# A change to a kernel

A Trainium2 kernel in raw Bass. Each change is traced through the code before it is run; then its result is given, and at the end why.

## The inputs

From the reference program:

~~~python
D_MODEL = 2048
BATCH = 1
SEQ = 512
DEPTH = 1
DEC_BATCH = 8
DEC_SEQ = 8
PAST_LEN = 512
PAGE_SIZE = 128
N_HEADS = 8
HEAD_DIM = 128
D_ATT = N_HEADS * HEAD_DIM
N_KV_HEADS = 2
GROUP = N_HEADS // N_KV_HEADS
IDX_HEADS = 16
IDX_DIM = 64
TOPK_MAX = 256
D_CONV = 1024
CONV_WIDTH = 31
N_META = 16
Q_BLOCK = 128
N_BRANCH = 2
DEEPNORM_ALPHA = (2.0 * DEPTH) ** 0.25
DEEPNORM_BETA = (8.0 * DEPTH) ** -0.25
LN_EPS = 1e-5
NEG = -1e30
IN_SPLITS = (D_ATT, N_KV_HEADS * HEAD_DIM, N_KV_HEADS * HEAD_DIM, IDX_HEADS * IDX_DIM, IDX_DIM,
             IDX_HEADS, D_ATT, 2 * D_CONV, D_CONV, N_BRANCH * D_MODEL)
D_IN = sum(IN_SPLITS)
kernel_name = 'dsa_conformer_gated_hybrid_step'
_drawn_inputs = setup_inputs
def setup_inputs(seed: int = 0) -> dict:
    key = jax.random.key(seed)
    ks = jax.random.split(key, 24)
    n_pages = PAST_LEN // PAGE_SIZE
    n_used = DEC_BATCH * n_pages
    n_phys = (n_used * 5 + 3) // 4
    f32 = jnp.float32
    nrm = lambda k, s: jax.random.normal(k, s, f32)
    page_table = jax.random.permutation(ks[6], n_phys)[:n_used].reshape(DEC_BATCH, n_pages).astype(jnp.int32)
    return {
        'x_prompt': nrm(ks[0], (BATCH, SEQ, D_MODEL)),
        'x_sample': nrm(ks[1], (DEC_BATCH, DEC_SEQ, D_MODEL)),
        'cache_k': nrm(ks[2], (n_phys, PAGE_SIZE, N_KV_HEADS, HEAD_DIM)),
        'cache_v': nrm(ks[3], (n_phys, PAGE_SIZE, N_KV_HEADS, HEAD_DIM)),
        'cache_idx_k': nrm(ks[4], (n_phys, PAGE_SIZE, IDX_DIM)),
        'state_conv': 0.5 * nrm(ks[5], (DEC_BATCH, CONV_WIDTH - 1, D_CONV)),
        'page_table': page_table,
        'meta_tokens': nrm(ks[7], (N_META, D_MODEL)),
        'w_in': nrm(ks[8], (D_MODEL, D_IN)) * D_MODEL ** -0.5,
        'ln_idx_g': 1.0 + 0.05 * nrm(ks[9], (IDX_DIM,)),
        'ln_idx_b': 0.02 * nrm(ks[10], (IDX_DIM,)),
        'w_dw': nrm(ks[11], (CONV_WIDTH, D_CONV)) * CONV_WIDTH ** -0.5,
        'b_dw': 0.02 * nrm(ks[12], (D_CONV,)),
        'ln_conv_g': 1.0 + 0.05 * nrm(ks[13], (D_CONV,)),
        'ln_conv_b': 0.02 * nrm(ks[14], (D_CONV,)),
        'w_att_out': nrm(ks[15], (D_ATT, D_MODEL)) * (D_ATT ** -0.5 * DEEPNORM_BETA),
        'w_conv_out': nrm(ks[16], (D_CONV, D_MODEL)) * (D_CONV ** -0.5 * DEEPNORM_BETA),
        'w_o': nrm(ks[17], (D_MODEL, D_MODEL)) * (D_MODEL ** -0.5 * DEEPNORM_BETA),
        'ln_post_g': 1.0 + 0.05 * nrm(ks[18], (D_MODEL,)),
        'ln_post_b': 0.02 * nrm(ks[19], (D_MODEL,)),
    }
def setup_inputs(seed=0):
    import zlib
    import numpy as np
    out = dict(_drawn_inputs(seed))
    spreads = {}
    factors = {'b_dw': 8.0, 'ln_conv_g': 8.0, 'ln_conv_b': 47.727, 'ln_post_b': 2.917, 'cache_k': 2.939}
    for name, (base, spread) in spreads.items():
        noise = np.random.default_rng([zlib.crc32(name.encode()), seed]).standard_normal(out[name].shape)
        drawn = base * np.exp(spread * noise) if base else spread * noise
        out[name] = __import__('jax').numpy.asarray(drawn.astype(out[name].dtype))
    for name, factor in factors.items():
        out[name] = (out[name] * factor).astype(out[name].dtype)
    return out
~~~

## The kernel

This version passes the check below. Parts that the changes do not touch are left out, as marked.

~~~python
from contextlib import ExitStack
import concourse.bass as bass
import numpy as np
from concourse import mybir
F32 = mybir.dt.float32
F32R = mybir.dt.float32r
I32 = mybir.dt.int32
ALU = mybir.AluOpType
ACT = mybir.ActivationFunctionType
AX_X = mybir.AxisListType.X
ds = bass.ds
P = 128
# ... lines 13 to 15 left out
LP = SEQ + META
DB = 8
DS = 8
PAST = 512
PAGES = PAST // P
HEADS, DH, KVH = 8, 128, 2
GROUP = HEADS // KVH
# ... lines 23 to 28 left out
TOK = LP + DB * DS
# ... lines 30 to 37 left out
TILES = 5
ROWS = [P, P, P, P, TOK - 4 * P]
LAST = LP - 4 * P
LS = PAST + DS
CUT = dict(q=0, kv=1024, iq=1536, ik=2560, za=2640, ga=3664, gb=4688, zc=5712, gt=6736)
MASKED = -3.0e38
TAKEN = -3.4e38
BETWEEN = -3.2e38
FAR = -1.0e32
PAD = 8
TOP_P = min(256, SEQ // 4)
TOP_S = min(256, LS // 4)
EXT = TAIL + LP
UW = EXT + DB * (TAIL + DS)
N_KV, N_IK, N_IQ, N_Q, N_GT, N_ZA, N_CU, N_Z2, N_G2, N_BR, N_WO = 0, 4, 5, 13, 21, 45, 47, 71, 77, 85, 101
CHUNKS = 8
CU_STEP = 3
N_TAIL = N_G2 - 2
ZA_FIRST = N_CU - N_ZA
N_END = 117
# ... lines 58 to 64 stand in the diff
    c[:, C_ID:C_ID + P] = np.eye(P)
    c[:, C_TRI:C_TRI + P] = np.where(p[None, :] > p[:, None], MASKED, 0.0)
    c[:, C_DIV:C_DIV + DS] = (p[:, None] % DS) == np.arange(DS)[None, :]
    c[:, C_DIV2:C_DIV2 + LAST] = (p[:, None] % LAST) == np.arange(LAST)[None, :]
    for g in range(KVH):
        c[:, C_SLOPE + g] = 2.0 ** -(1.0 + g * GROUP + (p // DS) % GROUP)
    c[:, C_SLOPE + KVH] = 2.0 ** -(1.0 + p // LAST)
    c[:, C_PAD:C_PAD + PAD] = -MASKED
    c[LAST:, C_PAD + PAD - (TOP_S - TOP_P):C_PAD + PAD] = MASKED
    new = np.zeros((P, META), np.float32)
    for r in range(ROWS[4]):
        seen = r + 1 if r < LAST else (r - LAST) % DS + 1
        new[r, seen:] = MASKED
    c[:, C_NEW:C_NEW + META] = new
    e = np.zeros((P, E_END), np.float32)
    k = np.arange(LP)
    e[:, E_DIST:E_DIST + LP] = k[None, :] - p[:, None]
# ... lines 82 to 92 stand in the diff
        return "za", n - N_ZA
    if n >= N_Z2:
        return "zc", n - N_Z2 + ZA_FIRST
    j, part = divmod(n - N_CU, CU_STEP)
    if part < 2:
        return ("ga", "gb")[part], j
    return ("za", j + ZA_FIRST) if j + ZA_FIRST < CHUNKS else ("zc", j + ZA_FIRST - CHUNKS)
def landed_after():
    total, out = [0, 0], []
    for n in range(N_END):
        total[n % 2] += 32 if N_BR <= n < N_WO else 16
        out.append(total[n % 2])
    return out
LANDED = landed_after()
def build(nc, x_prompt, x_sample, cache_k, cache_v, cache_idx_k, state_conv, page_table,
          w_in, ln_idx_g, ln_idx_b, w_dw, b_dw, ln_conv_g, ln_conv_b, w_att_out, w_conv_out, w_o,
          ln_post_g, ln_post_b, x_turned, consts, consts2,
          y_prompt, y_sample, k_prompt, v_prompt, idx_k_prompt, conv_prompt,
# ... lines 111 to 116 stand in the diff
    XB = KC * TOK * 4
    xhi = at("xhi", [P, KC, TOK], F32R, 0)
    xlo = at("xlo", [P, KC, TOK], F32R, XB)
    y = at("y", [P, TILES, D], F32, 0)
    post_g = at("post_g", [P, D], F32, TILES * D * 4)
    post_b = at("post_b", [P, D], F32, (TILES + 1) * D * 4)
    w_extra = at("w_extra", [P, 2, D], F32R, (TILES + 2) * D * 4)
    W0 = 2 * XB
    BL = KC * P * 4
    raw = at("raw", [P, 2, KC * P], F32, W0)
    whi = at("whi", [P, 2, KC * P], F32R, W0 + 2 * BL)
    wlo = at("wlo", [P, 2, KC * P], F32R, W0 + 4 * BL)
    B0 = W0 + 6 * BL
    HB = 8 * TOK * 4
    xn = at("xn", [P, KC, TOK], F32, B0)
    qT = at("qT", [P, 8, TOK], F32, B0)
    iqT = at("iqT", [P, 8, TOK], F32, B0 + HB)
# ... lines 134 to 140 stand in the diff
    idx_gb = at("idx_gb", [P, 2, IDIM], F32, B0 + 17408)
    R0 = B0 + 2 * HB
    kT = at("kT", [P, KVH, TOK], F32, R0)
    ik_new = at("ik_new", [P, DB * DS], F32, R0 + 4736)
    iq_last = at("iq_last", [P, IH // 2 * LAST], F32, R0 + 5248)
    w_last = at("w_last", [P, 2, ROWS[4]], F32, R0 + 5760)
    kv = at("kv", [P, TILES, 2 * KVH * DH], F32, R0 + 7104)
    v_new = at("v_new", [DS, DB // 2, KVH * DH], F32, R0 + 7104)
    scores_s = at("scores_s", [P, KVH, LP], F32, R0 + 13120)
    S0 = R0 + 17344
    bias_w = [P, 2 * P, 3 * P, 4 * P, PAD + LP]
    bias_at = [0, P, 3 * P, 6 * P, 10 * P]
    bias = at("bias", [P, sum(bias_w)], F32, S0)
    vT = at("vT", [P, KVH, TOK], F32, S0)
    scores = at("scores", [P, 2, LP], F32, S0 + 7264)
    ikiw = at("ikiw", [P, TILES, IDIM + IH], F32, S0 + 11488)
    tmp_gate = at("tmp_gate", [P, 2, OUTW], F32, S0 + 7264)
    pT = at("pT", [P, GROUP, 4 * P], F32, S0 + 12000)
    bias_s = at("bias_s", [P, LP], F32, S0 + 2048)
    ikiwT = at("ikiwT", [IDIM + IH, TOK], F32, S0 + 17184)
    ikT2 = at("ikT2", [P, LP], F32, S0 + 15136)
    w_sel = at("w_sel", [P, DB, ROWS[4]], F32, S0 + 17248)
    o_rows = at("o_rows", [P, KVH * DH], F32, R0 + 13120)
    q_last = at("q_last", [P, HEADS * LAST], F32, R0 + 4736)
    iq_new = at("iq_new", [P, DB // 2, 2, IH // 2 * DS], F32, S0 + 13088)
    q_new = at("q_new", [P, KVH, DB, GROUP * DS], F32, S0)
# ... lines 167 to 171 left out
    mixed = at("mixed", [P, KC, 2 * OUTW], F32R, B0)
# ... lines 173 to 175 left out
    both_gates = at("both_gates", [P, KC, 2 * OUTW], F32, B0)
    gate0, gate1 = both_gates[:, :, 0:OUTW], both_gates[:, :, OUTW:]
    M0 = B0 + 2 * XB
# ... lines 179 to 183 left out
    ik_norm = at("ik_norm", [P, TILES, 2, IDIM], F32, M0 + 3488)
    few = at("few", [P, 2, LAST + DB // 2 * DS], F32, M0 + 3488 + 4096)
    probs = at("probs", [P, GROUP, 4 * P], F32, M0 + 3488)
    probs_last = at("probs_last", [P, LP], F32, M0 + 3488)
    kTs = at("kTs", [P, DB // 2, PAST], F32, M0 + 3488)
# ... lines 189 to 193 left out
    yst = at("yst", [P, TILES, 24], F32, M0 + 3488 + 4736)
# ... lines 195 to 210 left out
    with ExitStack() as ctx:
        ps_t = ctx.enter_context(nc.psum_tensor("ps", [P, 8 * 512], F32))
        ps = ps_t[:, :].rearrange("p (b n) -> p b n", b=8)
        def sem(name):
            return ctx.enter_context(nc.semaphore(name))
# ... lines 216 to 221 left out
        consts2_here = sem("consts2_here")
# ... lines 223 to 260 left out
        bias_ready = sem("bias_ready")
        gate_stored = [sem("gate_stored0"), sem("gate_stored1")]
        logits_out = sem("logits_out")
        max_ready = sem("max_ready")
        exp_ready = sem("exp_ready")
        probs_ready = sem("probs_ready")
        pT_out = sem("pT_out")
        pT_ready = sem("pT_ready")
        o_out = sem("o_out")
        o_taken = sem("o_taken")
        q_last_ready = sem("q_last_ready")
        last_logits = sem("last_logits")
        last_max = sem("last_max")
        last_exp = sem("last_exp")
        last_probs = sem("last_probs")
        last_pT_out = sem("last_pT_out")
# ... lines 277 to 284 stand in the diff
        s_logits = sem("s_logits")
        s_max = sem("s_max")
        s_exp = sem("s_exp")
        s_probs = sem("s_probs")
        s_pT_out = sem("s_pT_out")
        s_pT_ready = sem("s_pT_ready")
        s_o_out = sem("s_o_out")
        s_o_rows = sem("s_o_rows")
        s_o_turned = sem("s_o_turned")
        s_o_taken = sem("s_o_taken")
        za_used = sem("za_used")
        state_here = sem("state_here")
        state_out = sem("state_out")
        state_taken = sem("state_taken")
        conv_done = sem("conv_done")
        conv_summed = sem("conv_summed")
# ... lines 301 to 341 left out
        groups = [(i, h0, nh) for i, nh in ((0, 8), (1, 8), (2, 4), (3, 4)) for h0 in range(0, HEADS, nh)]
        GROUPS = len(groups)
        S_LAST, O_LAST = GROUPS, GROUPS + 1
        S_NEW = [GROUPS + 2 + k for k in range(4)]
        O_NEW = [GROUPS + 4, GROUPS + 6]
# ... lines 347 to 361 left out
        def few_cols(v):
            return slice(0, LAST) if v < 2 else slice(LAST + DS * (v // 2 - 1), LAST + DS * (v // 2))
# ... lines 364 to 366 left out
        def y_parts(i):
            return 2 if i < TILES - 1 else 4
# ... lines 369 to 378 left out
        def _(sp):
# ... lines 380 to 421 left out
            for r, v in enumerate((ln_idx_g, ln_idx_b)):
                sp.dma_start(idx_gb[:, r, :], v.rearrange("(o c) -> o c", o=1).broadcast_to([P, IDIM])
# ... lines 424 to 436 left out
            sp.dma_start(iw_dram[:, :], ikiw[0:ROWS[4], 4, IDIM:]).then_inc(iw_stored, 16)
            sp.wait_ge(iw_stored, 16)
            for h in range(IH):
                p0 = 64 * (h % 2) + DS * (h // 2)
                sp.dma_start(wcol[p0:p0 + DS, :], iw_dram[LAST:ROWS[4], h:h + 1].rearrange("(b t) o -> t (b o)", t=DS),
                             allow_slow_non_contiguous=True).then_inc(wcol_here, 16)
            for j in range(IH // 2):
                sp.dma_start(wcol_last[LAST * j:LAST * (j + 1), :], iw_dram[0:LAST, 2 * j:2 * j + 2]
                             ).then_inc(wcol_here, 16)
            load_tile(N_Q, CUT["q"], N_Q % 2)
            sp.wait_ge(kv_ready, TILES)
# ... lines 448 to 452 left out
            for c, o, s in ((0, k_prompt, k_sample), (1, v_prompt, v_sample)):
                sp.dma_start(o[0, 4 * P:LP].rearrange("t g d -> t (g d)"),
                             kv[0:LAST, 4, 256 * c:256 * c + 256]).then_inc(stored, 16)
                sp.dma_start(s.rearrange("b t g d -> (b t) (g d)"),
                             kv[LAST:ROWS[4], 4, 256 * c:256 * c + 256]).then_inc(stored, 16)
                stores[0] += 2
            kv_stores = stores[0]
            sp.wait_ge(ik_ready, TILES)
            for t in range(4):
                sp.dma_start(idx_k_prompt[0, t * P:(t + 1) * P, :], ik_norm[:, t, 0, :]).then_inc(idx_stored, 16)
            sp.dma_start(idx_k_prompt[0, 4 * P:LP, :], ik_norm[0:LAST, 4, 0, :]).then_inc(idx_stored, 16)
            sp.dma_start(idx_k_sample.rearrange("b t d -> (b t) d"), ik_norm[LAST:ROWS[4], 4, 0, :]
                         ).then_inc(idx_stored, 16)
            for q in (1, 2):
                load_tile(N_Q + q, CUT["q"] + q * P, (N_Q + q) % 2)
            sp.wait_ge(idx_out, HEAD_UNITS)
            sp.wait_ge(iq_new_ready, IH // 2)
            for p in range(DB // 2):
                load_idx(2 * p)
# ... lines 472 to 478 stand in the diff
            def load_v(half, some=range(4)):
                for b in some:
                    for n in range(PAGES):
                        v = page(4 * half + b, n)
                        sp.dma_start(vpage[:, b, n, :], cache_v[ds(v, 1)].rearrange("a t g d -> (a t) (g d)")
                                     ).then_inc(vpage_here, 16)
            def load_k(k, some=range(4)):
                half, g = divmod(k, KVH)
                for b4 in some:
                    for n in range(PAGES):
                        v = page(4 * half + b4, n)
                        sp.dma_start(kTs[:, b4, n * P:(n + 1) * P],
                                     cache_k[ds(v, 1), g].rearrange("a d t -> (a d) t")).then_inc(kTs_here, 16)
            def load_v_new(half):
                sp.dma_start(v_new[:, :, :], v_sample[4 * half:4 * half + 4].rearrange("b t g d -> t b (g d)")
# ... lines 494 to 499 left out
            sp.wait_ge(bias_ready, TILES)
# ... lines 501 to 560 left out
            for v, dst in ((ln_post_g, post_g), (ln_post_b, post_b)):
                sp.dma_start(dst[:, :], v.rearrange("(o c) -> o c", o=1).broadcast_to([P, D])).then_inc(post_here, 16)
# ... lines 563 to 582 left out
            def link(ins):
                steps[0] += 1
                ins.then_inc(pool_step, 1)
                pool.wait_ge(pool_step, steps[0])
# ... lines 587 to 661 left out
        def _(act):
# ... lines 663 to 725 left out
            nc.scalar.activation(ikiw[0:ROWS[4], 4, :], ps[0:ROWS[4], 5, 320:400], ACT.Copy).then_inc(ikiw_ready, 1)
# ... lines 727 to 731 left out
            for t in range(TILES):
                act.wait_ge(kv_out, t + 1)
                nc.scalar.activation(kv[0:ROWS[t], t, :], ps[0:ROWS[t], KV_BANKS[t], :], ACT.Copy).then_inc(kv_ready, 1)
# ... lines 735 to 739 left out
            nc.scalar.activation(ikT2[:, 512:LP], ps[:, 4, 0:LAST], ACT.Copy)
            nc.scalar.activation(ik_new[:, :], ps[:, 4, LAST:80], ACT.Copy).then_inc(turned_taken, 1)
# ... lines 742 to 748 left out
            for q in range(8):
# ... lines 750 to 754 left out
                if q == 1:
                    act.wait_ge(few_out, 1)
                    nc.scalar.activation(few[:, :, :], ps[:, 6:8, 0:LAST + DB // 2 * DS], ACT.Relu, scale=scale
# ... lines 758 to 765 left out
                if q == PROD_PAIRS + 1:
                    act.wait_ge(sums_out, PRODS)
                    s4 = bias[0:ROWS[4], bias_at[4] + PAD:]
                    nc.scalar.activation(s4[:, 0:512], ps[0:ROWS[4], 6, :], ACT.Copy).then_inc(last_scored, 1)
                    nc.scalar.activation(s4[:, 512:], ps[0:ROWS[4], 7, P:P + LAST], ACT.Copy).then_inc(last_scored, 1)
# ... lines 771 to 778 left out
            def before_pair(s):
                if 1 <= s <= GROUPS:
                    i, h0, nh = groups[s - 1]
                    if s >= 2:
                        act.wait_ge(o_out, s - 1)
                    for k in range(4):
                        act.wait_ge(pT_out, 4 * (s - 1) + k + 1)
                        if nh == 8:
                            src, dst = [a.rearrange("p (u t) -> p u t", u=2)[:, :, 0:(i + 1) * P]
                                        for a in (ps[:, 4 + k, :], pT[:, k, :])]
                        else:
                            src, dst = [a[:, 0:(i + 1) * P] for a in (ps[:, 4 + k, :], pT[:, k, :])]
                        nc.scalar.activation(dst, src, ACT.Copy).then_inc(pT_ready, 1)
                if s == O_LAST:
                    act.wait_ge(last_pT_out, 1)
                    nc.scalar.activation(pT[:, 0, :], ps[:, 5, :], ACT.Copy)
                    nc.scalar.activation(pT[0:LAST, 1, 0:P], ps[0:LAST, 6, 0:P], ACT.Copy).then_inc(last_pT_ready, 1)
                if s in O_NEW:
                    half = O_NEW.index(s)
                    for g in range(KVH):
# ... lines 799 to 804 stand in the diff
                    for j, (h, count, k, off) in enumerate(units(s)):
                        act.wait_ge(max_ready, count + 1)
                        nc.scalar.activation(probs[:, k, off:off + n], probs[:, k, off:off + n], ACT.Exp,
                                             bias=neg_max[:, j:j + 1], accum_out=exp_sum[:, j:j + 1]
                                             ).then_inc(exp_ready, 1)
                if s == S_LAST:
                    act.wait_ge(last_max, 1)
                    nc.scalar.activation(probs_last[:, :], probs_last[:, :], ACT.Exp, bias=neg_max[:, 0:1],
                                         accum_out=exp_sum[:, 0:1]).then_inc(last_exp, 1)
                if s in (S_NEW[1], S_NEW[3]):
                    half = S_NEW.index(s) // 2
                    for g in range(KVH):
                        act.wait_ge(s_max, 2 * half + g + 1)
                        nc.scalar.activation(scores_s[:, g, 0:LS], scores_s[:, g, 0:LS], ACT.Exp,
                                             bias=neg_max[:, g:g + 1], accum_out=exp_sum[:, g:g + 1]).then_inc(s_exp, 1)
            for s in range(PAIRS):
                before_pair(s)
                for b in range(2):
                    n = N_GT + 2 * s + b
# ... lines 824 to 829 stand in the diff
            split_hi(N_ZA + 1, (N_ZA + 1) % 2, LANDED[N_ZA + 1])
            for t in gate_stored:
                act.wait_ge(t, 16 * PAIRS)
            act.wait_ge(s_o_out, 2)
            def take_za(j, b):
                s = j % 2
                if j >= 2:
                    act.wait_ge(za_used, j - 1)
                nc.scalar.activation(flat(tmp_lin, s), tile_ps(b), ACT.Copy, scale=0.5)
                nc.scalar.activation(flat(tmp_tanh, s), tile_ps(b), ACT.Tanh, scale=0.5).then_inc(tile_taken, 1)
            def take_ga(j, b):
                if j == 0:
                    act.wait_ge(state_taken, 4)
                row = U[:, j, :]
                nc.scalar.activation(row[:, TAIL:TAIL + HALF], ps[:, 2 * b, 0:HALF], ACT.Copy, scale=0.5)
# ... lines 845 to 876 left out
            def normed(j):
# ... lines 878 to 881 left out
                nc.scalar.activation(tmp_lin[:, b, META:LP], U[:, j, TAIL + META:EXT], ACT.Identity,
                                     scale=half_g[:, j:j + 1], bias=half_b[:, j:j + 1])
                nc.scalar.activation(tmp_lin[:, b, LP:TOK].rearrange("p (b t) -> p b t", b=DB),
                                     sample_cols(U, j)[:, :, TAIL:], ACT.Identity,
                                     scale=half_g[:, j:j + 1], bias=half_b[:, j:j + 1]).then_inc(lin_ready, 1)
# ... lines 887 to 926 left out
            for r in range(16):
# ... lines 928 to 940 left out
                if r == 1:
                    act.wait_ge(y_here, 16 * TILES)
# ... lines 943 to 950 left out
        def _(dve):
            steps = [0]
            def link(ins):
                steps[0] += 1
                ins.then_inc(dve_step, 1)
                dve.wait_ge(dve_step, steps[0])
# ... lines 957 to 965 left out
            for t in range(TILES):
                r = ROWS[t]
# ... lines 968 to 973 left out
            for t in range(TILES):
                r = ROWS[t]
# ... lines 976 to 984 left out
            def sc(i):
                rows = P if i < 4 else ROWS[4]
                return bias[0:rows, bias_at[i]:bias_at[i] + bias_w[i]]
            def gather(j):
                nc.vector.tensor_copy(iq_last[:, LAST * j:LAST * (j + 1)], iqT[:, j, 4 * P:LP])
# ... lines 990 to 1007 left out
            for b in range(DB):
                nc.vector.tensor_scalar(w_sel[:, b, LAST + DS * b:LAST + DS * b + DS], cst[:, C_DIV:C_DIV + DS],
                                        wcol[:, b:b + 1], None, ALU.mult).then_inc(wsel_ready, 1)
            for par in range(2):
                nc.vector.tensor_scalar(w_last[:, par, 0:LAST], cst[:, C_DIV2:C_DIV2 + LAST],
                                        wcol_last[:, par:par + 1], None, ALU.mult).then_inc(wsel_ready, 1)
            dve.wait_ge(relu_used, HEAD_UNITS)
            for i in range(1, 4):
                link(nc.vector.tensor_tensor(sc(i)[:, i * P:(i + 1) * P], sc(i)[:, i * P:(i + 1) * P],
                                             cst[:, C_TRI:C_TRI + P], ALU.add))
            link(nc.vector.tensor_copy(sc(4)[:, 0:PAD], cst[0:ROWS[4], C_PAD:C_PAD + PAD]))
            def bias_of(i):
                rows = P if i < 4 else ROWS[4]
                s = sc(i) if i < 4 else sc(4)[:, PAD:]
                n = bias_w[i] if i < 4 else LP
                link(nc.vector.tensor_scalar(s, s, BETWEEN, FAR, ALU.is_ge, ALU.mult))
                dist = dist_c[0:rows, 0:n] if i < 4 else dist_c[0:rows, LP:LP + n]
                nc.vector.scalar_tensor_tensor(s, dist, float(-i * P) if i < 4 else 0.0, s, ALU.add, ALU.add
                                               ).then_inc(bias_ready, 1)
            done = 0
# ... lines 1028 to 1034 stand in the diff
                    nc.vector.tensor_tensor(sc(0), sc(0), dist_c[:, 0:P], ALU.add).then_inc(bias_ready, 1)
                    dve.wait_ge(last_scored, 2)
                    link(nc.vector.tensor_tensor(sc(4)[:, PAD + 4 * P:], sc(4)[:, PAD + 4 * P:],
                                                 cst[0:ROWS[4], C_NEW:C_NEW + META], ALU.add))
                with dve.Fori(0, rounds) as r:
                    nc.vector.max(top8[0:rows, :], sc(i)).then_inc(topk_step, 1)
                    dve.wait_ge(topk_step, done + 1 + r * 2)
                    nc.vector.memset(wait_carrier, 0.0)
                    nc.vector.match_replace(sc(i), top8[0:rows, :], sc(i), TAKEN).then_inc(topk_step, 1)
                    dve.wait_ge(topk_step, done + 2 + r * 2)
                done += 2 * rounds
            bias_of(4)
            dve.wait_ge(bias_ready, TILES)
            dve.wait_ge(tile_taken, N_GT - C_OF + 2)
            dve.wait_ge(dwT_ready, 1)
            nc.vector.tensor_copy(q_last[:, :].rearrange("p (h t) -> p h t", h=HEADS), qT[:, :, 4 * P:LP]
                                  ).then_inc(q_last_ready, 1)
            for s in range(GROUPS + 1):
                if s >= 1:
                    i, h0, nh = groups[s - 1]
                    dve.wait_ge(o_out, s)
                    nc.vector.tensor_copy(qT[:, h0:h0 + nh, i * P:(i + 1) * P],
                                          ps_t[:, 4 * 512:4 * 512 + nh * P].rearrange("p (r t) -> p r t", r=nh)
                                          ).then_inc(o_taken, 1)
                if s == GROUPS:
                    break
                i = groups[s][0]
                n = (i + 1) * P
                for j, (h, count, k, off) in enumerate(units(s)):
                    t = probs[:, k, off:off + n]
                    dve.wait_ge(logits_out, 4 * s + k + 1)
                    link(nc.vector.scalar_tensor_tensor(t, sc(i)[:, 0:n], 2.0 ** -(h + 1.0),
                                                        ps[:, 4 + (k + 2) % 4, off:off + n], ALU.mult, ALU.add))
                    nc.vector.tensor_reduce(neg_max[:, j:j + 1], t, AX_X, ALU.max, negate=True).then_inc(max_ready, 1)
                for j, (h, count, k, off) in enumerate(units(s)):
                    t = probs[:, k, off:off + n]
# ... lines 1071 to 1079 stand in the diff
            nc.vector.tensor_reduce(neg_max[:, 0:1], probs_last[:, :], AX_X, ALU.max, negate=True
                                    ).then_inc(last_max, 1)
            dve.wait_ge(last_exp, 1)
            link(nc.vector.reciprocal(inv_sum[:, 0:1], exp_sum[:, 0:1]))
            nc.vector.tensor_scalar(probs_last[:, :], probs_last[:, :], inv_sum[:, 0:1], None, ALU.mult
                                    ).then_inc(last_probs, 1)
            dve.wait_ge(last_o_out, 1)
            nc.vector.tensor_copy(qT[:, :, 4 * P:LP], ps[:, 7, 0:P].rearrange("p (h t) -> p h t", h=HEADS)
                                  ).then_inc(last_o_taken, 1)
            for h in range(HEADS):
                r = h % GROUP
                nc.vector.tensor_copy(q_new[:, h // GROUP, :, DS * r:DS * r + DS],
                                      qT[:, h, LP:TOK].rearrange("p (b t) -> p b t", b=DB)).then_inc(q_new_ready, 1)
            def rows_taken(half):
                dve.wait_ge(s_o_out, half + 1)
                nc.vector.tensor_copy(o_rows[:, :], ps[:, 7, 0:KVH * DH]).then_inc(s_o_rows, 1)
            def outputs_taken(half):
                dve.wait_ge(s_o_turned, half + 1)
                for g in range(KVH):
                    at0 = LP + 32 * half
                    link(nc.vector.tensor_copy(
                        qT[:, 4 * g:4 * g + 4, at0:at0 + 32].rearrange("p r (b t) -> p r b t", b=4),
# ... lines 1102 to 1111 stand in the diff
                for g in range(KVH):
                    slope = cst[:, C_SLOPE + g:C_SLOPE + g + 1]
                    nc.vector.scalar_tensor_tensor(scores_s[:, g, 0:PAST], bias_s[:, 0:PAST], slope,
                                                   ps[:, 4 + g, :], ALU.mult, ALU.add)
                    link(nc.vector.scalar_tensor_tensor(scores_s[:, g, PAST:LS], bias_s[:, PAST:LS], slope,
                                                        ps[:, 6, DS * g:DS * g + DS], ALU.mult, ALU.add))
                    nc.vector.tensor_reduce(neg_max[:, g:g + 1], scores_s[:, g, 0:LS], AX_X, ALU.max, negate=True
                                            ).then_inc(s_max, 1)
                for g in range(KVH):
                    t = scores_s[:, g, 0:LS]
                    dve.wait_ge(s_exp, 2 * half + g + 1)
                    link(nc.vector.reciprocal(inv_sum[:, g:g + 1], exp_sum[:, g:g + 1]))
                    nc.vector.tensor_scalar(t, t, inv_sum[:, g:g + 1], None, ALU.mult).then_inc(s_probs, 1)
                rows_taken(half)
            outputs_taken(1)
# ... lines 1127 to 1250 left out
            for n in range(4):
                for i, t in enumerate(Y_ORDER if n == 3 else range(TILES)):
# ... lines 1253 to 1265 left out
                    dve.wait_ge(y_taken, TILES * (n + 1) + i + 1)
# ... lines 1267 to 1283 left out
        def _(pe):
            mm = nc.tensor.matmul
            def block_ready(n):
                pe.wait_ge(lo_ready, n + 1)
            def rows_block(n, buf, act_hi, act_lo, k0, first, last, out_sem, empty=None, ready=True,
                           some=range(TILES), bank=0, heights=YROWS, quarters=False, halves=None):
# ... lines 1290 to 1292 left out
                for t in some:
# ... lines 1294 to 1297 left out
                    for k in range(4):
                        if quarters:
                            pe.wait_ge(last_lo, k + 1)
                        if r == DB * DS:
# ... lines 1302 to 1304 left out
                            mm(*(high if ends else both), start=(first and k == 0), stop=False)
                            ins = mm(*(both if ends else high), start=False, stop=ends)
                            continue
                        for m, (a, b) in enumerate(((act_hi, 0), (act_lo, 0), (act_hi, 1))):
                            ins = mm(ps[0:r, (bank + t) % 8, :], a[:, k0 + k, cols], w[b][:, k, :],
                                     start=(first and k == 0 and m == 0), stop=(last and k == 3 and m == 2))
                    if t == TILES - 1:
# ... lines 1312 to 1314 left out
            def tile_block(buf, bank, k0=0, kn=KC, t0=META, width=OUTH, each=None):
                w = [t[:, buf, :].rearrange("p (k c) -> p k c", k=KC) for t in (whi, wlo)]
                for k in range(k0, k0 + kn):
                    for m, (b, x) in enumerate(((0, xhi), (0, xlo), (1, xhi))):
                        for half in range((TOK - t0) // width):
                            ins = mm(ps[:, bank + half, 0:width], w[b][:, k, :],
# ... lines 1321 to 1344 left out
            for _ in range(10):
                mm(ps[:, 7, 0:P], ones[:, :], ones[:, :], start=True, stop=True)
            for n in range(4):
                w = [t[:, n % 2, :].rearrange("p (k c) -> p k c", k=4) for t in (whi, wlo)]
                for k in range(4):
                    if n == 0 and k == 0:
                        for m, (b, x, here) in enumerate(((0, xhi, first_hi), (0, xlo, xlo_ready), (1, xhi, first_lo))):
# ... lines 1352 to 1354 left out
                            for c in range(2 * KVH):
                                for half in range(2):
                                    mm(ps[:, 2 * c + half, 0:HALF], w[b][:, 0, c * DH:(c + 1) * DH],
# ... lines 1358 to 1364 left out
                    for c in range(2 * KVH):
                        for m, (b, x) in enumerate(((0, xhi), (0, xlo), (1, xhi))):
                            for half in range(2):
                                ins = mm(ps[:, 2 * c + half, 0:HALF], w[b][:, k, c * DH:(c + 1) * DH],
# ... lines 1369 to 1376 left out
            for k in range(KC):
                for m, (b, x) in enumerate(((0, xhi), (0, xlo), (1, xhi))):
                    for half in range(2):
                        ins = mm(ps[0:80, 2 + half, 0:HALF], w[b][:, k, :], x[:, k, half * HALF:(half + 1) * HALF],
# ... lines 1381 to 1390 left out
            for t in range(TILES):
                ins = nc.tensor.transpose(ps[0:ROWS[t], 5, 80 * t:80 * t + 80], ikiwT[:, t * P:t * P + ROWS[t]],
# ... lines 1393 to 1396 left out
            for t in range(TILES):
                for c in range(2 * KVH):
                    src = (kT[:, c, :] if c < KVH else vT[:, c - KVH, :])[:, t * P:t * P + ROWS[t]]
                    ins = nc.tensor.transpose(ps[0:ROWS[t], KV_BANKS[t], c * DH:(c + 1) * DH], src, ident)
                ins.then_inc(kv_out, 1)
            one_tile(N_IQ, 1, t0=IQ0, width=IQW)
            pe.wait_ge(kv_ready, TILES)
            pe.wait_ge(ik_ready, TILES)
# ... lines 1405 to 1408 left out
            r = ROWS[4]
            nc.tensor.transpose(ps[:, 4, 0:80], ik_norm[0:r, 4, :, :].rearrange("p c d -> p (c d)"),
                                cst[0:r, C_ID:C_ID + r]).then_inc(turned, 1)
            def idx_units(u0, u1):
                for u in range(u0, u1):
# ... lines 1414 to 1419 left out
                    mm(ps[:, unit_bank[u], 0:n], iqT[half, h // 2, i * P:(i + 1) * P], ikT2[half, 0:n],
# ... lines 1421 to 1435 left out
            def idx_products(p):
# ... lines 1437 to 1439 left out
                for v in (2 * p, 2 * p + 1):
                    queries, keys, _ = idx_operands(v)
                    mm(ps[:, 4 + v % 2, :], queries, keys, start=True, stop=True).then_inc(prod_out, 1)
            def idx_select(v):
                return w_last[:, v, :] if v < 2 else w_sel[:, v - 2, :]
            def idx_sums(p):
                pe.wait_ge(prod_ready, 2 * p + 2)
                for v in (2 * p, 2 * p + 1):
                    mm(ps[0:ROWS[4], 6, :], idx_select(v), scores[:, v % 2, 0:512], start=(v == 0),
                       stop=(v == PRODS - 1)).then_inc(sums_out, 1)
            for q in range(8):
                if q == 1:
                    pe.wait_ge(iq_new_ready, IH // 2)
                    pe.wait_ge(relu_ready, HEAD_UNITS)
                    for v in range(PRODS):
                        queries, _, newest = idx_operands(v)
                        ins = mm(ps[:, 7 - v % 2, few_cols(v)], queries, newest, start=True, stop=True)
# ... lines 1457 to 1464 left out
                if q == 2:
                    for v in range(PRODS):
                        n = LAST if v < 2 else DS
                        mm(ps[0:ROWS[4], 7, P:P + n], idx_select(v), few[:, 1 - v % 2, few_cols(v)], start=(v == 0),
# ... lines 1469 to 1474 left out
            def logits_new(k):
                half, g = divmod(k, KVH)
                for b4 in range(4):
                    mm(ps[32 * b4:32 * b4 + 32, 4 + g, :], q_new[:, g, 4 * half + b4, :], kTs[:, b4, :],
                       start=True, stop=True)
                for b4 in range(4):
                    b = 4 * half + b4
                    mm(ps[32 * b4:32 * b4 + 32, 6, DS * g:DS * g + DS], q_new[:, g, b, :],
                       kT[:, g, LP + DS * b:LP + DS * b + DS], start=True, stop=True).then_inc(s_logits, 1)
            def before_pair(s):
                if 1 <= s <= GROUPS:
# ... lines 1486 to 1493 left out
                if s == O_LAST:
# ... lines 1495 to 1497 left out
                    nc.tensor.transpose(ps[0:LAST, 6, 0:P], probs_last[:, 4 * P:LP], ident).then_inc(last_pT_out, 1)
                if s in O_NEW:
                    half = O_NEW.index(s)
                    pe.wait_ge(s_probs, 2 * half + 2)
                    for g in range(KVH):
                        for n in range(PAGES):
                            nc.tensor.transpose(ps[:, 4 + g, n * P:n * P + P], scores_s[:, g, n * P:n * P + P], ident)
                        nc.tensor.transpose(ps[0:DS, 6 + g, 0:P], scores_s[:, g, PAST:LS], ident).then_inc(s_pT_out, 1)
            def within_pair(s):
                if 1 <= s <= GROUPS:
                    i, h0, nh = groups[s - 1]
                    for j, (h, count, k, off) in enumerate(units(s - 1)):
                        pe.wait_ge(pT_ready, 4 * (s - 1) + k + 1)
                        g0 = KVH * DH + h // GROUP * DH
                        for c in range(i + 1):
                            ins = mm(ps[:, 4 + j // 4, (j % 4) * P:(j % 4 + 1) * P], kv[:, c, g0:g0 + DH],
                                     pT[:, k, off + c * P:off + (c + 1) * P], start=(c == 0), stop=(c == i))
                    ins.then_inc(o_out, 1)
                if s < GROUPS:
                    i = groups[s][0]
                    for j, (h, count, k, off) in enumerate(units(s)):
                        if s and k == 2:
                            pe.wait_ge(o_taken, s)
                        ins = mm(ps[:, 4 + (k + 2) % 4, off:off + (i + 1) * P], qT[:, h, i * P:(i + 1) * P],
                                 kT[:, h // GROUP, 0:(i + 1) * P], start=True, stop=True)
# ... lines 1523 to 1534 stand in the diff
                        ins = mm(ps[rows, 6, 0:LAST], q_last[:, rows], kT[:, g, 512:LP], start=True, stop=True)
                    ins.then_inc(last_logits, 1)
                if s == O_LAST:
                    pe.wait_ge(last_pT_ready, 1)
                    for g in range(KVH):
                        g0 = KVH * DH + g * DH
                        cols = slice(64 * g, 64 * g + 64)
                        for c in range(4):
                            mm(ps[:, 7, cols], kv[:, c, g0:g0 + DH], pT[:, 0, c * P + 64 * g:c * P + 64 * g + 64],
                               start=(c == 0), stop=False)
                        ins = mm(ps[:, 7, cols], kv[0:LAST, 4, g0:g0 + DH], pT[0:LAST, 1, cols], start=False, stop=True)
                    ins.then_inc(last_o_out, 1)
                if s in O_NEW:
                    half = O_NEW.index(s)
                    pe.wait_ge(vpage_here, 16 * PAGES * 4 * (half + 1))
                    pe.wait_ge(v_new_here, 16 * (half + 1))
                    pe.wait_ge(s_pT_ready, 2 * half + 2)
                    for g in range(KVH):
                        v, out = slice(g * DH, (g + 1) * DH), slice(g * P, (g + 1) * P)
                        for n in range(PAGES):
                            for b4 in range(4):
                                mm(ps[32 * b4:32 * b4 + 32, 7, out], pT[:, g, n * P + 32 * b4:n * P + 32 * b4 + 32],
                                   vpage[:, b4, n, v], start=(n == 0), stop=False)
                        for b4 in range(4):
                            rows = slice(32 * b4, 32 * b4 + 32)
                            ins = mm(ps[rows, 7, out], pT_new[:, g, rows], v_new[:, b4, v], start=False, stop=True)
                    ins.then_inc(s_o_out, 1)
                if s in S_NEW:
                    k = S_NEW.index(s)
                    if k == 0:
# ... lines 1565 to 1581 stand in the diff
                    ins = nc.tensor.transpose(ps[:, 7, g * P:(g + 1) * P], o_rows[:, g * DH:(g + 1) * DH], ident)
                ins.then_inc(s_o_turned, 1)
# ... lines 1584 to 1590 stand in the diff
                    pe.wait_ge(tile_taken, N_GT - C_OF + 2)
                within_pair(s)
                if s == O_NEW[1]:
                    turn_outputs(1)
                one_tile(N_GT + 2 * s, 1)
            pe.wait_ge(s_o_taken, 2)
            pe.wait_ge(state_here, 32)
            for c in range(16):
                j, part = c // 2, c % 2
                ins = nc.tensor.transpose(ps[:, 4 + c // 4, c % 4 * 4 * TAIL:(c % 4 + 1) * 4 * TAIL],
                                          state[0:4 * TAIL, part, j * P:(j + 1) * P],
                                          cst[0:4 * TAIL, C_ID:C_ID + 4 * TAIL])
                if c % 4 == 3:
                    ins.then_inc(state_out, 1)
            for n in range(N_CU, N_TAIL):
# ... lines 1606 to 1615 left out
            for half in range(2):
                ins = mm(ps[:, 6 + half, 0:OUTH], ones[:, :], c_sum[:, META + half * OUTH:META + (half + 1) * OUTH],
# ... lines 1618 to 1621 left out
            for half in range(2):
                ins = mm(ps[:, 4 + half, 0:OUTH], ones[:, :], c_sum[:, META + half * OUTH:META + (half + 1) * OUTH],
# ... lines 1624 to 1629 left out
            for k in range(KC):
                pe.wait_ge(xlo_ready, KC + k + 1)
                for m, (b, x) in enumerate(((whi, xhi), (whi, xlo), (wlo, xhi))):
                    for half in range(2):
                        ins = mm(ps[:, 4 + 2 * (k // 8) + half, 0:OUTH], b[:, 1, k * P:(k + 1) * P],
# ... lines 1635 to 1647 left out
            with pe.Fori(0, 3) as i:
                for r in range(4):
                    pe.wait_ge(mlo_ready, 2 * (4 * r + 4))
                    rows_block(N_WO + r + i * 4, (N_WO + r) % 2, mhi, mlo, 4 * r, r == 0, r == 3, y_out,
                               i * TILES if r == 0 else None, bank=Y_BANK)
            rows_block(N_END - 4, N_END % 2, mhi, mlo, 0, True, False, y_out, 3 * TILES, bank=Y_BANK)
# ... lines 1654 to 1666 left out
def kernel(**inputs):
# ... lines 1668 to 1679 left out
    for name, a in zip(("consts", "consts2"), shape_constants()):
        arrays[f"in_{name}_dram"] = a
    for name, a in arrays.items():
        args.append(nc.dram_tensor(name, a.shape, _mybir.dt.from_np(a.dtype), kind="ExternalInput").ap())
    for i, shape in enumerate(OUTS):
        args.append(nc.dram_tensor(f"out_{i}_dram", shape, _mybir.dt.float32, kind="ExternalOutput").ap())
# ... lines 1686 to 1688 left out
~~~

## The check

Each version is built for the chip and then run in the instruction-level simulator with its race detector on. The run must end, and the outputs must be finite and agree with the reference within bounds. A version can fail by a data race, a semaphore race, a deadlock, NaN or inf, wrong values, a read of memory that it has not written, or a refusal by the build. The simulator fills memory that was never written with NaN and refuses most reads of bytes that still belong to an earlier tile. The race detector takes semaphore waits and drains, with what follows from them, as order. Queue order serves between TensorE's matmuls and transposes, except in the row-tile case below; on another engine it does not order a compute instruction's write after an earlier compute instruction's read, whatever the distance. It also counts as data races, when nothing orders them, two engines on one PSUM bank and 32-partition quadrant, reads included; two matmuls from different row tiles of one tiling mode into one bank and quadrant; and two Pool instructions in which different Q7 cores both read or both write the same 16 partitions, the cores being counted from each operand's start partition. A wait on an engine's compute instruction covers its earlier compute instructions. Most reads of SBUF or PSUM bytes last written under another tensor's name are refused, padding included.

## Change 1, to the kernel above

~~~diff
--- before.py
+++ after.py
@@ -58,7 +58,7 @@
 C_OF = N_IQ
 GT1 = N_ZA - N_GT
 C_ID, C_TRI, C_DIV, C_SLOPE, C_PAD, C_NEW, C_DIV2, C_END = 0, 128, 256, 264, 267, 275, 291, 307
-E_DIST, E_DIST4, E_REP, E_END = 0, LP, 2 * LP, 2 * LP + 3 * P
+E_DIST, E_DIST4, E_END = 0, LP, 2 * LP
 def shape_constants():
     c = np.zeros((P, C_END), np.float32)
     p = np.arange(P)
@@ -82,11 +82,6 @@
     for r in range(ROWS[4]):
         at = 4 * P + r if r < LAST else PAST + (r - LAST) % DS
         e[r, E_DIST4:E_DIST4 + LP] = k - at
-    for half in range(2):
-        for m in range(P):
-            b, t = m // (GROUP * DS), m % DS
-            e[LAST + DS * (4 * half + b) + t, E_REP + half * P + m] = 1.0
-    e[p % LAST, E_REP + 2 * P + p] = 1.0
     return c, e
 def kind_at(n):
     if n < N_CU:
@@ -111,6 +106,7 @@
           k_sample, v_sample, idx_k_sample, conv_sample):
     gates = nc.dram_tensor("gates_dram", [32, P, OUTW], F32)
     iw_dram = nc.dram_tensor("iw_dram", [ROWS[4], IH], F32)
+    bias_dram = nc.dram_tensor("bias_dram", [ROWS[4], LP], F32)
     base = -(-nc.sbuf_base // 32) * 32
     def at(name, shape, dt, offset):
         return nc.alloc_sbuf_tensor_at(name, shape, dt, offset=base + offset)
@@ -134,7 +130,6 @@
     zc = at("zc", [P, 8, TOK], F32, B0 + HB)
     vpage = at("vpage", [P, 4, PAGES, 2 * DH], F32, B0 + HB)
     dist_c = at("dist_c", [P, 2 * LP], F32, B0 + HB)
-    rep_c = at("rep_c", [P, 3 * P], F32, B0 + HB + 16384)
     idx_kT = at("idx_kT", [P, DB // 2, PAST], F32, B0 + HB + 4224)
     relus = at("relus", [P, 8, 4 * P], F32, B0)
     dw_rows = at("dw_rows", [CW + 3, DC], F32, B0 + 13312)
@@ -277,8 +272,8 @@
         last_pT_ready = sem("last_pT_ready")
         last_o_out = sem("last_o_out")
         last_o_taken = sem("last_o_taken")
-        rep_out = sem("rep_out")
-        rep_taken = sem("rep_taken")
+        bias_stored = sem("bias_stored")
+        bias_here = sem("bias_here")
         kTs_here = sem("kTs_here")
         vpage_here = sem("vpage_here")
         v_new_here = sem("v_new_here")
@@ -472,7 +467,6 @@
                 load_idx(2 * p + 1)
                 if p == 0:
                     sp.dma_start(dist_c[:, :], consts2[:, 0:2 * LP]).then_inc(consts2_here, 16)
-                    sp.dma_start(rep_c[:, :], consts2[:, E_REP:E_END]).then_inc(consts2_here, 16)
                 q = p + 3
                 load_tile(N_Q + q, CUT["q"] + q * P, (N_Q + q) % 2)
             load_tile(N_Q + 7, CUT["q"] + 7 * P, (N_Q + 7) % 2)
@@ -799,6 +793,22 @@
                         act.wait_ge(s_pT_out, 2 * half + g + 1)
                         nc.scalar.activation(pT[:, g, :], ps[:, 4 + g, :], ACT.Copy)
                         nc.scalar.activation(pT_new[:, g, :], ps[0:DS, 6 + g, 0:P], ACT.Copy).then_inc(s_pT_ready, 1)
+            def store_biases():
+                act.wait_ge(bias_ready, TILES)
+                act.dma_start(bias_dram[:, :], bias[0:ROWS[4], bias_at[4] + PAD:bias_at[4] + PAD + LP]
+                              ).then_inc(bias_stored, 16)
+            def load_biases_last():
+                act.wait_ge(bias_stored, 16)
+                act.dma_start(bias_s[:, :],
+                              bias_dram[0:LAST, :].rearrange("(o t) c -> o t c", o=1).broadcast_to([HEADS, LAST, LP])
+                              ).then_inc(bias_here, 16)
+            def load_biases(half):
+                for b in range(4):
+                    r0 = LAST + DS * (4 * half + b)
+                    act.dma_start(bias_s[32 * b:32 * b + 32, 0:LS],
+                                  bias_dram[r0:r0 + DS, 0:LS].rearrange("(o t) c -> o t c", o=1
+                                                                        ).broadcast_to([GROUP, DS, LS])
+                                  ).then_inc(bias_here, 16)
             def exps(s):
                 if s < GROUPS:
                     n = (groups[s][0] + 1) * P
@@ -824,6 +834,14 @@
                     split_hi(n + 1, (n + 1) % 2, LANDED[n + 1])
                     if b == 1:
                         exps(s)
+                        if s == 1:
+                            store_biases()
+                        if s == GROUPS - 1:
+                            load_biases_last()
+                        if s == S_LAST:
+                            load_biases(0)
+                        if s == S_NEW[1]:
+                            load_biases(1)
                     act.wait_ge(block_used, n + 1)
                     take_gate(s, b)
             before_pair(PAIRS)
@@ -1028,7 +1046,7 @@
             for i, rounds in ((1, TOP_P // 8), (2, TOP_P // 8), (3, TOP_P // 8), (4, (TOP_S + 6) // 8)):
                 rows = P if i < 4 else ROWS[4]
                 if i == 4:
-                    dve.wait_ge(consts2_here, 32)
+                    dve.wait_ge(consts2_here, 16)
                     for k in range(1, 4):
                         bias_of(k)
                     link(nc.vector.tensor_scalar(sc(0), cst[:, C_TRI:C_TRI + P], 1e-6, None, ALU.mult))
@@ -1071,9 +1089,8 @@
                     dve.wait_ge(exp_ready, count + 1)
                     link(nc.vector.reciprocal(inv_sum[:, j:j + 1], exp_sum[:, j:j + 1]))
                     nc.vector.tensor_scalar(t, t, inv_sum[:, j:j + 1], None, ALU.mult).then_inc(probs_ready, 1)
+            dve.wait_ge(bias_here, 16)
             dve.wait_ge(last_logits, 1)
-            nc.vector.tensor_copy(bias_s[:, 0:512], ps[:, 7, :])
-            link(nc.vector.tensor_copy(bias_s[:, 512:LP], ps[:, 6, 64:64 + LAST]))
             link(nc.vector.scalar_tensor_tensor(probs_last[:, :], bias_s[:, :],
                                                 cst[:, C_SLOPE + KVH:C_SLOPE + KVH + 1],
                                                 ps_t[:, 5 * 512:5 * 512 + LP], ALU.mult, ALU.add))
@@ -1102,10 +1119,7 @@
                         ps[:, 7, g * P:(g + 1) * P].rearrange("p (b r t) -> p r b t", b=4, r=4)))
                 dve.sem_inc(s_o_taken, 1)
             for half in range(2):
-                dve.wait_ge(rep_out, half + 1)
-                nc.vector.tensor_copy(bias_s[:, 0:PAST], ps[:, 7, :])
-                nc.vector.tensor_copy(bias_s[:, PAST:LS], ps[:, 6, 64:64 + DS]).then_inc(rep_taken, 1)
-                dve.wait_ge(rep_taken, half + 1)
+                dve.wait_ge(bias_here, 16 * (1 + 4 * (half + 1)))
                 if half:
                     outputs_taken(0)
                 dve.wait_ge(s_logits, 8 * half + 8)
@@ -1523,12 +1537,8 @@
                         if (j + 1) % (groups[s][2] // 4) == 0:
                             ins.then_inc(logits_out, 1)
                 if s == S_LAST:
-                    r = ROWS[4]
-                    s4 = bias[0:r, bias_at[4] + PAD:bias_at[4] + PAD + LP]
-                    mm(ps[:, 7, :], rep_c[0:r, 2 * P:3 * P], s4[:, 0:512], start=True, stop=True)
-                    mm(ps[:, 6, 64:64 + LAST], rep_c[0:r, 2 * P:3 * P], s4[:, 512:LP], start=True, stop=True)
                     pe.wait_ge(q_last_ready, 1)
-                    pe.wait_ge(o_taken, GROUPS)
+                    pe.wait_ge(o_taken, GROUPS - 1)
                     for g in range(KVH):
                         rows = slice(64 * g, 64 * g + 64)
                         mm(ps[rows, 5, :], q_last[:, rows], kT[:, g, 0:512], start=True, stop=True)
@@ -1565,17 +1575,7 @@
                         pe.wait_ge(last_o_taken, 1)
                         pe.wait_ge(q_new_ready, HEADS)
                     pe.wait_ge(kTs_here, 16 * PAGES * 4 * (k + 1))
-                    if k == 1 or k == 3:
-                        pe.wait_ge(rep_taken, k // 2 + 1)
                     logits_new(k)
-                    if k % 2 == 0:
-                        r = ROWS[4]
-                        s4 = bias[0:r, bias_at[4] + PAD:bias_at[4] + PAD + LS]
-                        sel = rep_c[0:r, (k // 2) * P:(k // 2 + 1) * P]
-                        if k == 2:
-                            pe.wait_ge(s_o_rows, 1)
-                        mm(ps[:, 7, :], sel, s4[:, 0:512], start=True, stop=True)
-                        mm(ps[:, 6, 64:64 + DS], sel, s4[:, 512:LS], start=True, stop=True).then_inc(rep_out, 1)
             def turn_outputs(half):
                 pe.wait_ge(s_o_rows, half + 1)
                 for g in range(KVH):
@@ -1584,7 +1584,6 @@
             for s in range(PAIRS + 1):
                 before_pair(s)
                 if s == O_NEW[0] + 1:
-                    pe.wait_ge(rep_taken, 2)
                     turn_outputs(0)
                 one_tile(N_GT + 2 * s, 0)
                 if s == 0:
~~~

### Trace

1. Hunks in order.
- `E_REP` and its fill go; `consts2` shrinks to 2·528 columns.
- `bias_dram` [80, 528] is added; `rep_c` is dropped.
- `rep_out`/`rep_taken` become `bias_stored`/`bias_here`.
- SP drops the `rep_c` load.
- ACT gains `store_biases`, `load_biases_last` and `load_biases(half)`, called at s = 1, GROUPS−1, S_LAST and S_NEW[1].
- DVE waits `consts2_here` 16, then `bias_here` 16, 80 and 144; its PSUM copies into `bias_s` go.
- PE loses the selection matmuls into banks 7 and 6 and the waits on `rep_taken` and `s_o_rows`; `o_taken, GROUPS` becomes `GROUPS - 1`.

2. Numbers. `groups` gives (0,0,8), (1,0,8), (2,0,4), (2,4,4), (3,0,4), (3,4,4), so GROUPS = 6, S_LAST = 6, O_LAST = 7, S_NEW = 8, 9, 10, 11 and O_NEW = 10, 12.

3. Constants. `dist_c` takes `consts2[:, 0:2 * LP]`, now the whole array. One DMA of 16 remains and DVE waits 16. No printed line uses `rep_c` or `E_REP` any longer. This place is sound.

4. Store. At ACT s = 1, b = 1, `act.wait_ge(bias_ready, TILES)` needs 5: three from `bias_of(1..3)`, one from `sc(0)`, one from `bias_of(4)`. DVE does all five before group 0, and `exps(1)` has already waited on maxima of group 1, so no cycle arises. The source `bias[0:80, 1288:1816]` is written in full under the name `bias`: ACT copies 0:512 and 512:528, DVE finishes them. The destination is [80, 528], equal in shape.

5. First load against the alias. `bias_s` spans S0+2048 to S0+4160, which is `bias` columns 512 to 1039: the tail of sc(2) (384..767) and the head of sc(3) (768..1279). Could the DMA overwrite sc(3) while DVE still reads it for group 5? The load is issued after `exps(5)`, which waits `max_ready` for every unit of group 5. Each `max_ready` follows the linked `scalar_tensor_tensor` that reads `sc(i)`. Group 5 is the last reader, so the overwrite is ordered. sc(4) starts at byte 5120 and is not touched.

6. DRAM read after write. Two DMAs on one queue are not ordered, as the Trainium skill's DMA page states; only the full completion count is. `act.wait_ge(bias_stored, 16)` stands before the first load, and `bias_stored` has that one source. The later loads follow on ACT after the same wait.

7. Contents. The last-tile load broadcasts rows 0..15 to [8, 16, 528], so partition 16h+t holds row t; the removed matrix had `p % LAST`. The sample load puts row r0+t at partition 32b+8r+t, with r0 = 16+8(4·half+b); the removed matrix had b = m//32, t = m%8. Both match. For half 1, b = 3, r0 = 72 and the slice 72:80 is the last in range. Columns 0:520 are loaded and 0:520 are read.

8. Shapes of the DMAs. The destination is 2-D ([128, 528] or [32, 520]) and the source 3-D ([8, 16, 528] or [4, 8, 520]). Element counts agree: 67584 and 16640. Rows are contiguous and only the source repeats, which the skill's DMA page allows. The destination takes its partitions from dim 0 alone, so the mis-addressing of later dims does not apply. Whether the builder demands equal ranks is not stated; the other printed DMAs happen to match ranks. This remains a risk without a line to prove it a fault.

9. Reuse of `bias_s`. `load_biases(0)` follows `exps(6)`, which waits `last_max` 1; that reduce comes after the linked read of `bias_s`. The count goes from 16 to 16+64 = 80, and DVE waits 16·(1+4) = 80. `load_biases(1)` follows `exps(9)`, which waits `s_max` 1 and 2; a wait on an engine's compute instruction covers its earlier compute instructions, so all four `bias_s` reads of half 0 are covered. The count reaches 144, and DVE waits 16·9 = 144. Can the wait for 16 be met by a later DMA? Later loads are issued only after `last_max`, which follows that wait on DVE; likewise 80 before `s_max`. Each wait is met by exactly its own increments.

10. Cycles. DVE's wait for 16 needs ACT at s = 5, which needs only group 5 maxima. The wait for 80 needs `last_max`, already produced. The wait for 144 needs `s_max` 2 from half 0, which needs `s_logits` 8 from PE at s = 9. PE reaches that before its second tile of pair 9; ACT waited on `s_max` there already. No new loop appears.

11. `o_taken` at S_LAST. Does dropping 6 to 5 let PE hit a bank that DVE reads? Group 5's outputs have j = 0..3, so `4 + j // 4` is bank 4, and DVE's copy of nh·P = 512 columns reads bank 4 only. The q_last matmuls write bank 5 and bank 6 columns 0:16. ACT's reads of banks 4 to 7 are closed by `pT_ready` 21 to 24 in the group 5 loop just before. Bank 4 is next written at s = 8, after `last_o_taken`, which DVE raises after the group 5 copy. Different banks may be accessed together, so this holds.

12. Removed `rep_taken` at k = 1, 3. `logits_new(1)` writes banks 5 and 6; DVE reads banks 4 to 6 only after `s_logits` 8. At s = 10, `logits_new(2)` writes banks 4 and 6 while DVE may copy bank 7 in `rows_taken(0)`; ACT's reads of 4 to 7 ended with `s_pT_ready` 2. At s = 11, `logits_new(3)` writes 5 and 6 while DVE reads bank 7 in `outputs_taken(0)`. No shared bank.

13. Removed wait before `turn_outputs(0)`. It still waits `s_o_rows` 1, so DVE's bank 7 read and the `o_rows` write are done. `o_rows` shares bytes with `scores_s`; DVE rewrites `scores_s` for half 1 only after `outputs_taken(0)` waits `s_o_turned` 1. That closes the alias.

14. The last-tile logits. DVE reads `ps_t[:, 2560:3088]`, bank 5 and 16 columns of bank 6, after `last_logits`. `probs_last` overlaps `probs`; PE's transposes of group 5 precede `last_logits` on its queue. PE's wait in `before_pair` at O_LAST is left out and unchanged.

15. Weighing. No data race, stale read, miscount or cycle was found. The riskiest new access is the first DMA into `bias_s` over sc(3), closed by the `max_ready` waits in `exps(5)`. The residual doubt is the 2-D/3-D pairing at build and the lines left out. The forecast is a pass.

Verdict before the run: it passes the check (chance of passing: 82 in 100).

### Result

The version passed the check. It also gave the right result on a Trainium2 chip.

## Why change 1 passed

A near version was refused by the build:

~~~text
AssertionError: Cannot rearrange SBTensorHandle or PSumTensorHandle across different partitions
  line 1685, in kernel: build(nc, *args)
  line 655, in build: @block.scalar
  line 840, in _: load_biases_last()
  line 802, in load_biases_last: act.dma_start(bias_s[:, :].rearrange("(h t) c -> h t c", h=HEADS),
~~~

From that version to this one:

~~~diff
--- before.py
+++ after.py
@@ -800,5 +800,5 @@
             def load_biases_last():
                 act.wait_ge(bias_stored, 16)
-                act.dma_start(bias_s[:, :].rearrange("(h t) c -> h t c", h=HEADS),
+                act.dma_start(bias_s[:, :],
                               bias_dram[0:LAST, :].rearrange("(o t) c -> o t c", o=1).broadcast_to([HEADS, LAST, LP])
                               ).then_inc(bias_here, 16)
@@ -806,5 +806,5 @@
                 for b in range(4):
                     r0 = LAST + DS * (4 * half + b)
-                    act.dma_start(bias_s[32 * b:32 * b + 32, 0:LS].rearrange("(r t) c -> r t c", r=GROUP),
+                    act.dma_start(bias_s[32 * b:32 * b + 32, 0:LS],
                                   bias_dram[r0:r0 + DS, 0:LS].rearrange("(o t) c -> o t c", o=1
                                                                         ).broadcast_to([GROUP, DS, LS])
~~~

The change moves the spreading of bias rows from PE matmuls to DMAs through `bias_dram`. It could most easily have broken in how the SBUF destination is written. The near version wrote `bias_s[:, :].rearrange("(h t) c -> h t c", h=HEADS)`, which splits the partition axis of an SBUF tensor. The builder stopped in `load_biases_last` with "Cannot rearrange SBTensorHandle or PSumTensorHandle across different partitions". That rule comes from the message; the Trainium skill's SBUF page agrees that an operand's partitions come from dim 0 alone. Here `bias_s[:, :]` and `bias_s[32 * b:32 * b + 32, 0:LS]` keep partitions in dim 0. Only the DRAM source is split and broadcast, and the builder accepts the [128, 528] against [8, 16, 528] pairing.

The order also holds. `act.wait_ge(bias_stored, 16)` puts the read of `bias_dram` after its write. The first load, over columns 512 to 1039 of `bias`, follows the `max_ready` waits of group 5. The next loads follow `last_max` and `s_max` 2, after DVE has read the old `bias_s`. DVE then waits 16, 80 and 144, each reached only by the loads issued so far. On PE, `GROUPS - 1` is enough because the group 5 outputs lie in bank 4, while the new matmuls write banks 5 and 6.

The trace in hindsight. The forecast was right. Steps 5, 6 and 9 decided it, with step 11 for the shortened wait; their numbers recount. Step 10 is false in "which needs only group 5 maxima": ACT at s = 5 also waits `o_out` 4, `pT_out` up to 20 and `bias_stored` 16, besides its weight-block waits. None of these depends on the DVE wait for 16, so the absence of a cycle stands. Step 8 left the 2-D against 3-D pairing open; the result settles that it builds, and the near version shows that splitting the SBUF side does not. Step 14 rested partly on left-out lines for the group 5 transposes out of `probs`.

To carry over. When a broadcast through DRAM replaces on-chip replication, check that the SBUF side keeps its partitions in dim 0; then check the store-to-load semaphore and that each reload waits for the last read of the bytes it overwrites.
